# A change to a kernel

A Trainium2 kernel in raw Bass. Each change is traced through the code before it is run; then its result is given, and at the end why.

## The inputs

From the reference program:

~~~python
D_MODEL = 1024
BATCH = 1
SEQ = 512
DEPTH = 1
PLE_DIM = 256
D_MIX = D_MODEL
CONV_WIDTH = D_MIX // 2
CONV_HEADS = 8
POOL_WIDTH = D_MIX - CONV_WIDTH
POOL_WINDOWS = (2, 4, 8, 16)
POOL_GROUP = POOL_WIDTH // len(POOL_WINDOWS)
IN_PROJ_WIDTH = 3 * CONV_WIDTH + POOL_WIDTH
CONV_K = 3
PEER_HEADS = 8
PEER_QDIM = 256
PEER_HALF = PEER_QDIM // 2
N_KEYS = 128
N_EXPERTS = N_KEYS * N_KEYS
PEER_TOPK = 16
TOKEN_BLOCK = 128
EPS = 1e-6
DEPTH_2 = 2
CTX_LEN = 256
GRID_W = 64
N_MIXERS = 3
ROPE_BASE = 10000.0
BLOCK = 128
A_HEADS = 16
A_KV_HEADS = 4
A_GROUP = A_HEADS // A_KV_HEADS
A_HEAD_DIM = D_MODEL // A_HEADS
A_WIDTH = A_HEADS * A_HEAD_DIM
A_KV_WIDTH = A_KV_HEADS * A_HEAD_DIM
A_IN = 2 * A_WIDTH + 2 * A_KV_WIDTH
WINDOW = 128
B_HEADS = 16
B_NOPE = 64
B_ROPE = 32
B_V = 64
B_Q_LORA = D_MODEL // 2
B_KV_LORA = D_MODEL // 4
B_WIDTH = B_HEADS * B_V
B_IN = B_Q_LORA + B_KV_LORA + B_ROPE + B_WIDTH
C_INNER = 2 * D_MODEL
C_HEAD_DIM = 64
C_HEADS = C_INNER // C_HEAD_DIM
def setup_inputs(seed=0):
    out = dict(first_inputs(seed))
    for name, value in second_inputs(seed + 1).items():
        if name != "x":
            out[name + "_2"] = value
    return out
def setup_inputs(seed=0):
    import zlib
    import numpy as np
    out = dict(_drawn_inputs(seed))
    spreads = {}
    factors = {'g_ple': 7.696,
     'ctx_2': 3.675,
     'ada_b_2': 7.697,
     'norm_g_2': 8.0,
     'a_sink_2': 8.0,
     'b_q_norm_2': 8.0,
     'b_w_uq_2': 3.58,
     'b_kv_norm_2': 8.0}
    for name, (base, spread) in spreads.items():
        noise = np.random.default_rng([zlib.crc32(name.encode()), seed]).standard_normal(out[name].shape)
        drawn = base * np.exp(spread * noise) if base else spread * noise
        out[name] = __import__('jax').numpy.asarray(drawn.astype(out[name].dtype))
    for name, factor in factors.items():
        out[name] = (out[name] * factor).astype(out[name].dtype)
    return out
~~~

## The kernel

This version passes the check below. Parts that the changes do not touch are left out, as marked.

~~~python
import math
from collections import Counter
import numpy as np
import concourse.bass as bass
from concourse import mybir
from concourse.alu_op_type import AluOpType as ALU
F32 = mybir.dt.float32
F32R = mybir.dt.float32r
U32 = mybir.dt.uint32
AF = mybir.ActivationFunctionType
AX = mybir.AxisListType
P = 128
T = 512
NT = T // P
C = 256
TC = T + C
D = 1024
KC = D // P
# ... lines 19 to 29 left out
PICKED = P
# ... lines 31 to 37 left out
QUAD = 4
# ... lines 39 to 44 left out
UNITS = dict(w_in=16, w_o=8, w_q=16, up=KEYS, down=KEYS, ple=8, a_k=2, a_v=2, a_gate=8, a_q=8, a_out=8,
             b_kv=2, b_kr=1, b_q=4, b_gate=8, b_out=8)
# ... lines 47 to 50 left out
    at, out = 0, {}
# ... lines 52 to 55 left out
VEC, N_VEC = columns(VECTORS)
CON, N_CON = columns(CONSTANTS)
FIRST, N_UNITS = columns(UNITS)
def unit(name, n=0):
    return FIRST[name][0] + n
W_IN = [12, 13, 14, 15, 4, 8, 5, 9, 6, 10, 7, 11, 0, 1, 2, 3]
MIX_ORDER = [4, 5, 6, 7, 0, 1, 2, 3]
NORMS = {"mix": (KC, T, 0), "ffn": (KC, T, 4), "ple": (KC, T, 0), "a_ctx": (KC, C, 3), "a_x": (KC, T, 2),
# ... lines 64 to 70 stand in the diff
SQUARES += [(name, c) for c in range(6) for name in ("b_ctx", "b_x")]
SQUARES += [(name, c) for name in ("b_ctx", "b_x") for c in (6, 7)]
SQUARES += [("b_ckv_x", 0), ("b_ckv_x", 1), ("b_ckv_ctx", 0), ("b_ckv_ctx", 1)] + [("b_cq", c) for c in range(4)]
# ... lines 74 to 84 left out
    def tick(self, name, key, by=1):
        assert (name, key) not in self.value, (name, key)
        self.count[name] += by
        self.value[name, key] = self.count[name]
        return self.sem(name), by
    def at(self, name, key):
        value = self.known[name, key] if self.known else 1
        return self.sem(name), value
def write(nc, d, known):
    s = Signals(nc, known)
    tick, at = s.tick, s.at
    nc.alloc_sbuf_tensor("fence", [P, 92 * T], F32)
# ... lines 97 to 126 left out
    gathered = nc.alloc_sbuf_tensor("gathered", [P, T], F32)[:, :]
    fin_gain = nc.alloc_sbuf_tensor("fin_gain", [P, KC], F32)
    small = nc.alloc_sbuf_tensor("small", [P, 16, 8], F32)
    psum = nc.alloc_psum_tensor("psum", [P, 8 * T], F32)
    bank = [psum[:, b * T:(b + 1) * T] for b in range(8)]
    def V(name, col=0):
        first = VEC[name][0] + col
        return vec[:, first:first + 1]
    def K(name, rows=slice(0, P)):
        first, n = CON[name]
# ... lines 137 to 184 left out
    qr = [columns_at(8 * T + c * TC, TC) for c in range(5)] + [columns_at(72 * T + c * TC, TC) for c in range(2)] + [
        columns_at(88 * T, TC)]
    prob = [columns_at(first * T, 641) for first in (36, 38, 46, 90)]
    local_t = [[area(48, 4 * 3 * P), area(54, 4 * 3 * P)], [area(25, 4 * 3 * P), area(60, 4 * 3 * P)]]
    far_t = [[area(51, 2, TC), area(57, 2, TC)], [area(28, 2, TC), area(68, 2, TC)]]
    mask_r = rounded("mask_rounded", 24, T)
    SC = [psum[:, 0:2 * T], psum[:, 2 * T:4 * T]]
    PT = psum[:, 4 * T:6 * T]
    A_PT = [bank[4], bank[5]]
# ... lines 194 to 205 left out
    b_probt = [[area(first + 3 * half, TC // P, 2 * P) for half in range(2)] for first in (64, 10)]
    rope_rows = (slice(64, P), slice(0, 64))
    plain_rows = (slice(0, 64), slice(64, P))
# ... lines 209 to 215 stand in the diff
    def square_read(name, c):
        if name in GATHERED and c < KC - 1:
            return "gathered", (name, max(c, 1))
        return "norm_sum", (name, c)
    norm_src = {"mix": h, "ffn": h, "ple": h, "final": h, "a_x": h, "b_x": h, "out": h, "a_ctx": ctx, "b_ctx": ctx,
                "b_cq": cq, "b_ckv_x": ckv[:, :, 0:T], "b_ckv_ctx": ckv[:, :, T:TC]}
    norm_dst = norm_src | {"mix": xn, "ffn": xn, "ple": xn, "out": xn, "a_ctx": hc, "b_ctx": hc}
    def normed_at(name, c):
        return xn_a[:, c % 4, :] if name in ("a_x", "b_x") else norm_dst[name][:, c, :]
    def gain_of(name, c):
        of = {"mix": "g_mix", "ffn": "g_ffn", "ple": "g_ple", "final": "g_final", "out": "final_g", "b_cq": "q_norm",
# ... lines 227 to 229 left out
        if name == "a_x":
# ... lines 231 to 233 left out
    def shift_of(name, c):
        if name in ("mix", "ffn", "ple"):
            return None
        layer, j = "ab".index(name[0]), int(name.endswith("ctx"))
        return ada[:, layer, 0, c, j:j + 1]
    def norm_parts(name):
        return (ch, cl) if name.endswith("ctx") else (xh, xl)
    A_JOBS, B_JOBS = 16 * (TC // P), 16 * NT
    PROBS = 3
    def a_job(j):
        i, rest = divmod(j, 2 * (TC // P))
        return i, rest % 2, rest // 2
    def b_job(j):
# ... lines 247 to 253 stand in the diff
        return min(QUADS, n * QUADS // (KEYS - UNDER_ROUTER - LAST_UPS))
    ADA_AT = {}
    for name, n in [("w_in", n) for n in range(16)] + [("w_o", n) for n in range(8)] + [
            ("w_q", n // 3 * 2 + n % 3 // 2) for n in range(24)]:
        ADA_AT.setdefault(unit(name, n), []).append(len([j for js in ADA_AT.values() for j in js]))
# ... lines 259 to 293 left out
    def a_tiles(t):
        if t >= NT:
            return T, [4, 5]
        k0, k1 = max(0, t - 1), min(NT, t + 2)
        return T - (k1 - k0) * P, list(range(k0, k1)) + [4, 5]
    def tensor(PE):
# ... lines 300 to 309 left out
        def norm_sums(name):
            chunks = NORMS[name][0]
            for c in range(chunks):
                PE.wait_ge(*at("squared", (name, c)))
                sum_up(name, square(name, c), c == 0, c == chunks - 1).then_inc(*tick("norm_sum", (name, c)))
        def gathered_sums(name):
            chunks, width, _ = NORMS[name]
            PE.wait_ge(*at("gathered", (name, chunks - 2)))
            sum_up(name, sums[name][:, 0:width], True, False)
            PE.wait_ge(*at("squared", (name, chunks - 1)))
            sum_up(name, square(name, chunks - 1), False, True).then_inc(*tick("norm_sum", (name, chunks - 1)))
        def spread(name):
            part = NORMS[name][1] // 4
            if name == "mix":
                PE.wait_ge(*at("filled", "first"))
# ... lines 325 to 329 left out
        def chunk(u, b, k, parts, start, stop):
            w = u % 2
            if parts is not None:
                PE.wait_ge(*at("low", (parts, k)))
# ... lines 334 to 347 left out
        def dense(u, b, rh, rl, n, m, parts, ks, done, order=range(KC)):
            out, w = bank[b][0:m, 0:n], u % 2
            for k in order[:ks]:
                if parts is not None:
                    PE.wait_ge(*at("low", (parts, k)))
# ... lines 353 to 366 left out
        def on_context(u, b, m=P, parts=None):
            w = u % 2
            PE.wait_ge(*at("weights", u))
            for k in range(KC):
                if parts is not None:
                    PE.wait_ge(*at("low", (parts, k)))
# ... lines 373 to 416 left out
        for half in range(2):
# ... lines 418 to 421 left out
        def up_unit(i):
            if i >= 4:
                PE.wait_ge(*at("gelued", i - 4))
            elif i == 0:
                PE.wait_ge(*at("normed", ("ffn", KC - 1)))
# ... lines 427 to 494 left out
        norm_sums("ple")
# ... lines 496 to 500 left out
        spread("ple")
        on_x_pair(unit("ple"), (0, 1), "ple")
        for n in range(2, KC):
# ... lines 504 to 510 stand in the diff
        def rope(key, dst, b, rows, rot):
            PE.matmul(bank[b][0:rows, 0:T], rot, dst[0:rows, 0:T], start=True, stop=True).then_inc(
                *tick("rotated", key))
        on_context(unit("a_k"), 0, parts="a_ctx")
        PE.wait_ge(*at("gathered", ("a_x", KC - 2)))
        sum_up("a_x", sums["a_x"], True, False)
        PE.wait_ge(*at("gathered", ("final", KC - 2)))
        sum_up("a_x", sums["final"], False, False)
        sum_up("final", sums["final"], True, False)
        PE.wait_ge(*at("squared", ("a_x", KC - 1)))
        sum_up("a_x", square("a_x", KC - 1), False, False)
        PE.wait_ge(*at("squared", ("final", KC - 1)))
        sum_up("a_x", square("final", KC - 1), False, True).then_inc(*tick("norm_sum", ("a_x", KC - 1)))
        sum_up("final", square("final", KC - 1), False, True).then_inc(*tick("norm_sum", ("final", KC - 1)))
# ... lines 525 to 534 left out
        PE.wait_ge(*at("rooted", "final"))
        on_context(unit("a_v", 1), 3)
        PE.wait_ge(*at("roped", ("k", 0)))
# ... lines 538 to 550 left out
        for n in range(KC):
# ... lines 552 to 558 left out
            elif n == 2:
                PE.wait_ge(*at("vt", 1))
            elif n == 3:
                PE.wait_ge(*at("roped", ("k", 1)))
# ... lines 563 to 565 left out
        def q_rope(i):
            PE.wait_ge(*at("qr", i))
            rope(("q", i), qr[i], 2 * (i % 4), P, K("rot_a"))
        for i in range(8):
            if i < 4:
                PE.wait_ge(*at("a_silu", 4 + i))
                PE.wait_ge(*at("a_gate_ctx", 4 + i))
            else:
                PE.wait_ge(*at("roped", ("q", i - 4)))
# ... lines 575 to 581 stand in the diff
            lo, tiles = a_tiles(t)
            both = [(SC[half], slice(64 * half, 64 * half + 64)) for half in range(2)]
# ... lines 584 to 592 stand in the diff
            if t < NT:
                first = tiles[0]
                for sc, rows in both:
# ... lines 596 to 601 stand in the diff
                        cut = mask_r[:, 0:3 * P].rearrange("p (n c) -> p n c", c=P)[:, 0:3:2, :]
                    elif sides == [2]:
                        out, cut = sc[:, T - P:T], mask_r[:, 2 * P:3 * P]
                    else:
                        out, cut = sc[:, lo:lo + P], mask_r[:, 0:P]
# ... lines 607 to 620 stand in the diff
            PE.wait_ge(*at("normed", (key, j)))
            if j:
                PE.wait_ge(*at("prob_t", (key, j - 1)))
# ... lines 624 to 626 left out
        def a_weigh(i, piece):
            if piece == 0:
                for half in range(2):
                    PE.wait_ge(*at("prob_t", ("a", 12 * i + 6 + half)))
                if i:
                    PE.wait_ge(*at("a_gated", (i - 1, 1)))
            elif piece == 6:
                for half in range(2):
                    PE.wait_ge(*at("prob_t", ("a", 12 * i + 10 + half)))
                PE.wait_ge(*at("a_gated", (i, 0)))
            for half in range(2):
                kv = 2 * (i % 2) + half
                rows = slice(64 * half, 64 * half + 64)
                local, far = local_t[i % 2][half], far_t[i % 2][half]
                if piece < 2 or piece >= 6:
                    j = piece % 2
                    v = vt[:, 4 + j, kv * 64:(kv + 1) * 64]
                    if piece < 2:
                        last = PE.matmul(bank[6][rows, :], v, far[:, j, 0:T], start=j == 0, stop=False)
                    else:
                        last = PE.matmul(bank[6][rows, 0:C], v, far[:, j, T:TC], start=j == 0, stop=j == 1)
                else:
                    j = piece - 2
                    t0, t1 = max(0, j - 1), min(NT, j + 2)
                    cols = local[:, j * 3 * P + (t0 - j + 1) * P:j * 3 * P + (t1 - j + 1) * P]
                    last = PE.matmul(bank[6][rows, t0 * P:t1 * P], vt[:, j, kv * 64:(kv + 1) * 64], cols, start=False,
                                     stop=j == 3)
# ... lines 654 to 659 stand in the diff
                a_scores(j + 2)
            back, pieces = A_PIECES.get(t, (0, ()))
            if i >= back:
# ... lines 663 to 669 stand in the diff
            if n >= 3:
                PE.wait_ge(*at("a_out", n - 3))
            elif n < 2:
                PE.wait_ge(*at("exped", ("a", A_JOBS - 2 + n)))
            else:
                PE.wait_ge(*at("prob_t", ("a", A_JOBS - 1)))
# ... lines 676 to 680 left out
        for k in range(KC):
            if k == KC // 2:
                gathered_sums("b_ctx")
            chunk(unit("a_out", 6), 0, k, None, k == 0, k == KC - 1)
        spread("b_ctx")
# ... lines 686 to 707 left out
        for n in range(KC):
            if n < 4:
                PE.wait_ge(*at("cq", n))
            elif n == 4:
                PE.wait_ge(*at("roped", ("kr", 1)))
# ... lines 713 to 729 left out
        def project(pair, step):
            w = pair % 2
            if step == 0:
                PE.wait_ge(*at(f"pair{w}_loaded", pair))
                if pair:
                    PE.wait_ge(*at("qh", (pair - 1, 1)))
                    PE.wait_ge(*at("roped", ("qh", pair - 1, 1)))
# ... lines 737 to 747 left out
            else:
                i = step - 2
                if i:
                    PE.wait_ge(*at("qh", (pair, 0)))
                    PE.wait_ge(*at("roped", ("qh", pair, 0)))
# ... lines 753 to 757 left out
        def b_scores(j):
# ... lines 759 to 765 left out
            if t == 0:
                PE.wait_ge(*at("qh", (pair, half)))
                PE.wait_ge(*at("roped", ("qh", pair, half)))
# ... lines 769 to 771 left out
        def b_weigh(pair, two, piece):
            if piece == 0:
                PE.wait_ge(*at("prob_t", ("b", 8 * pair + 4 * two + 3)))
# ... lines 775 to 797 left out
        for piece in range(6):
            b_weigh(7, 1, piece)
        for n in range(KC):
# ... lines 801 to 803 left out
            elif n == 0:
                PE.wait_ge(*at("exped", ("b", B_JOBS - 1)))
                PE.wait_ge(*at("prob_t", ("b", B_JOBS - 1)))
# ... lines 807 to 811 left out
    def scalar(ACT):
        ACT.wait_ge(*at("filled", "eps"))
        def high_weights(u):
            if u >= N_UNITS:
                return
            ACT.wait_ge(*at(f"slot{u % RING}_loaded", u))
            if u >= 2:
                ACT.wait_ge(*at("unit", u - 2))
            ACT.activation(wh[u % 2], slots[u % RING], AF.Copy).then_inc(*tick("weights_high", u))
# ... lines 821 to 827 left out
        def root(name):
            chunks, width, b = NORMS[name]
            ACT.wait_ge(*at("norm_sum", (name, chunks - 1)))
# ... lines 831 to 836 left out
        def highs(name):
            for c in range(NORMS[name][0]):
                high = norm_parts(name)[0][:, c, :]
                ACT.wait_ge(*at("normed", (name, c)))
                if shift_of(name, c) is None:
                    ACT.activation(high, normed_at(name, c), AF.Copy).then_inc(*tick("high", (name, c)))
                else:
                    ACT.activation(high, normed_at(name, c), AF.Identity, bias=shift_of(name, c)).then_inc(
# ... lines 845 to 847 left out
        def high_part(name, k, src, high):
            ACT.activation(high, src, AF.Copy).then_inc(*tick("high", (name, k)))
# ... lines 850 to 858 left out
        for n in range(16):
# ... lines 860 to 865 left out
            if n % 2 == 0 and n < 12:
                ACT.wait_ge(*at("unit", u))
                ACT.activation(up[:, n, PAD:PAD + T] if n < 4 else z[:, (n - 4) // 2, :], bank[n % 4], AF.Copy).then_inc(
                    *tick(*taken(n)))
            if n % 2 == 0 and 6 <= n <= 12:
                c = (n - 6) // 2
                ACT.wait_ge(*at("z", c))
                ACT.activation(mix[:, c, :], z[:, c, :], AF.Copy, scale=V("conv_w", 4 + c)).then_inc(*tick("conv0", c))
        for g in range(4):
            ACT.wait_ge(*at("pool_sum", g))
            ACT.activation(mix[:, 4 + g, :], bank[4 + g], AF.Copy, scale=V("pool_scale", g)).then_inc(
# ... lines 877 to 893 left out
        for n in range(16):
# ... lines 895 to 897 left out
            if n % 2 == 0:
                ACT.wait_ge(*at("unit", u))
                ACT.activation(q[:, n, :], bank[n % 4], AF.Copy).then_inc(*tick("q_a", n))
# ... lines 901 to 925 left out
        for half in range(2):
            ACT.wait_ge(*at("x_turned", half))
            ACT.activation(x_rows[0:PICKED, half * T:(half + 1) * T], bank[6 + half][0:PICKED, :], AF.Copy).then_inc(
# ... lines 929 to 944 left out
        def stage_gates(i):
# ... lines 946 to 949 left out
            ACT.activation(stage[half % 2][:, :, where * QUAD:(where + 1) * QUAD],
                           bank[i % 4].rearrange("p (j k) -> p k j", j=QUAD), AF.Copy).then_inc(*tick("staged", i))
# ... lines 952 to 959 left out
        for a in range(3):
            ACT.wait_ge(*at("turned", a))
            ACT.activation(entry[a][:, PICKED:T], bank[a][:, PICKED:T], AF.Copy).then_inc(*tick("entered", a))
# ... lines 963 to 972 left out
        def hidden_high(e):
# ... lines 974 to 976 left out
            ACT.activation(hh[:, e % DOWN_RING, :], hidden[:, e % HID_RING, :], AF.Copy).then_inc(
# ... lines 978 to 988 left out
        for c in range(KC):
            ACT.wait_ge(*at("peer_added", c))
            square_chunk("ple", c)
        high_weights(unit("ple", 1))
        root("ple")
        highs("ple")
        def square_final(c):
            ACT.wait_ge(*at("ple_added", c))
            square_chunk("a_x", c)
# ... lines 998 to 1009 stand in the diff
                    square_chunk("a_ctx", c)
            elif n == 2:
                root("a_ctx")
                square_final(0)
                square_final(1)
            elif n == 3:
                highs("a_ctx")
# ... lines 1017 to 1020 left out
        high_weights(unit("a_k", 1))
        root("a_x")
        root("final")
        highs("a_x")
        for p in range(2):
# ... lines 1026 to 1029 left out
            ACT.activation(kt[:, p, 0:T], bank[(1, 5)[p]], AF.Copy).then_inc(*tick("kt", p))
        for p in range(2):
# ... lines 1032 to 1034 left out
            ACT.activation(v_rows[p][:, 0:T], bank[(2, 0)[p]], AF.Copy).then_inc(*tick("v_rows", p))
        def v_evict(p):
            ACT.wait_ge(*at("v_turned", p))
            ACT.activation(vt[:, :, p * P:(p + 1) * P], PT[:, 0:TC].rearrange("p (t v) -> p t v", v=P), AF.Copy).then_inc(
# ... lines 1039 to 1053 left out
        for i in range(8):
            u = unit("a_q", i)
            high_weights(u + 1)
# ... lines 1057 to 1059 left out
            ACT.activation(qr[i][:, 0:T], bank[2 * (i % 4)], AF.Copy, scale=A_SCALE).then_inc(*tick("qr", i))
        ACT.activation(mask_r[:, 3 * P:4 * P], K("ident"), AF.Copy)
        ACT.activation(mask_r[:, 0:3 * P], K("mask"), AF.Copy).then_inc(*tick("mask_r", 0))
# ... lines 1063 to 1068 left out
                           accum_out=sm[:, 2:3]).then_inc(*tick("exped", (key, j)))
        def a_exponents(j):
            exponents("a", j, prob, a_tiles(a_job(j)[2])[0], SINK + 1, j // 2 * 2 - 4)
# ... lines 1072 to 1078 stand in the diff
                if t == 0 and i >= 2:
                    ACT.wait_ge(*at("weighed", ("a", i - 2, 1)))
            if near:
                first = tiles[0] * 2 * P + (t + 1) * P
                where = local[:, first:first + near * 2 * P].rearrange("p (n c) -> p n c", c=2 * P)[:, :, 0:P]
# ... lines 1084 to 1090 stand in the diff
            last.then_inc(*tick("prob_t", ("a", j)))
        a_exponents(0)
        a_exponents(1)
# ... lines 1094 to 1105 left out
        for n in range(6):
            high_weights(unit("a_out", n) + 1)
            if n:
                ACT.wait_ge(*at("a_out", n - 1))
                square_chunk("b_ctx", n - 1)
                square_chunk("b_x", n - 1)
        high_weights(unit("a_out", 7))
        ACT.wait_ge(*at("a_out", 5))
        square_chunk("b_ctx", 5)
        square_chunk("b_x", 5)
        for c in (6, 7):
# ... lines 1117 to 1129 stand in the diff
            u = unit("b_kv", n)
            if n:
                high_weights(u + 1)
            ACT.wait_ge(*at("unit", u))
            ACT.activation(ckv[:, n, 0:T], bank[(0, 4)[n]], AF.Copy).then_inc(*tick("ckv", n))
        u = unit("b_kr")
        high_weights(u + 1)
# ... lines 1137 to 1140 left out
        for i in range(2):
            ACT.activation(kh[0][:, i, 0:T], bank[2], AF.Copy).then_inc(*tick("kr_x", i))
        for n in range(4):
            u = unit("b_q", n)
            high_weights(u + 1)
            ACT.wait_ge(*at("unit", u))
            ACT.activation(cq[:, n, :], bank[B_BANKS[n]], AF.Copy).then_inc(*tick("cq", n))
# ... lines 1148 to 1170 left out
        for n in range(2 * (TC // P)):
            t, half = divmod(n, 2)
            ACT.wait_ge(*at("v_up", n))
            ACT.activation(vp[:, t, half * T:(half + 1) * T], bank[B_BANKS[n % 8]], AF.Copy).then_inc(*tick("vp", n))
        def project(pair, step):
            k, q = kh[pair % 2], qh[pair % 2]
            if step < 2:
# ... lines 1178 to 1182 left out
                ACT.activation(k[64:P, 1, cols], bank[7][64:P, 0:n], AF.Copy).then_inc(*tick("k_head", (pair, step)))
# ... lines 1184 to 1190 left out
        def b_turn(j):
# ... lines 1192 to 1195 left out
            ACT.activation(b_probt[t // 2][half][:, :, t % 2 * P:(t % 2 + 1) * P],
                           PT[:, 0:TC].rearrange("p (n c) -> p n c", c=P), AF.Copy).then_inc(*tick("prob_t", ("b", j)))
# ... lines 1198 to 1221 left out
    def vector(DVE):
        DVE.wait_ge(*at("vec_loaded", 0))
        def low_weights(u):
            if u >= N_UNITS:
                return
            DVE.wait_ge(*at("weights_high", u))
            DVE.tensor_tensor(wl[u % 2], slots[u % RING], wh[u % 2].bitcast(F32), ALU.subtract).then_inc(
                *tick("weights", u))
        def invert(name):
            width = NORMS[name][1]
            one = inverse[name][:, 0:width // 4 if name in SPREAD else width]
            DVE.wait_ge(*at("rooted", name))
            DVE.reciprocal(one, one).then_inc(*tick("rstd", name))
            if name in SPREAD:
                DVE.wait_ge(*at("spread", name))
            else:
                DVE.wait_ge(*at("rstd", name))
        def normalise_chunk(name, c):
            by = bank[SPREAD[name]] if name in SPREAD else inverse[name]
# ... lines 1241 to 1261 stand in the diff
        def step(key, inst):
            inst.then_inc(*tick("step", key))
            DVE.wait_ge(*at("step", key))
# ... lines 1265 to 1274 left out
        low_weights(unit("w_in"))
        low_weights(unit("w_in", 1))
        norm("mix")
        DVE.wait_ge(*at("cond", 0))
        for n in range(16):
# ... lines 1280 to 1291 left out
            elif n >= 8 and n % 2 == 0:
# ... lines 1293 to 1297 left out
                DVE.scalar_tensor_tensor(y[:, 0:T - 1], z[:, c, 1:T], V("conv_w", 8 + c), y[:, 0:T - 1],
                                         ALU.mult, ALU.add).then_inc(*tick("conv2", c))
# ... lines 1300 to 1308 left out
        for n in range(8):
# ... lines 1310 to 1313 left out
            DVE.tensor_tensor(h[:, n, :], bank[n % 4], h[:, n, :], ALU.add).then_inc(*tick("mixed_in", n))
# ... lines 1315 to 1326 left out
        def finish_gates(job):
# ... lines 1328 to 1332 left out
            DVE.tensor_tensor(gate[:, t, cols].rearrange("p (n k) -> p n k", k=TOPK), e,
                              tot.rearrange("p (t o) -> p t o", o=1).to_broadcast([P, NT, TOPK]), ALU.mult).then_inc(
                                  *tick("gated", job))
            DVE.wait_ge(*at("gated", job))
        def route(job):
# ... lines 1338 to 1387 left out
            DVE.tensor_tensor(ex[job % 2], top, top[:, :, 0:1].to_broadcast([P, NT, TOPK]), ALU.subtract).then_inc(
# ... lines 1389 to 1405 left out
        def use_row(j):
# ... lines 1407 to 1426 left out
            else:
                DVE.wait_ge(*at("row_used", ROWS.index(("v", entry - 1))))
                DVE.scalar_tensor_tensor(row_acc, one, weight_of, row_acc, ALU.mult, ALU.add).then_inc(
# ... lines 1430 to 1438 left out
        def one_hots(i):
            b = i % 4
            first = PICKED + i * QUAD
# ... lines 1442 to 1466 left out
        def hidden_low(e):
            DVE.wait_ge(*at("weighted", e))
            DVE.wait_ge(*at("hidden_high", e))
            DVE.tensor_tensor(hl[:, e % DOWN_RING, :], hidden[:, e % HID_RING, :],
                              hh[:, e % DOWN_RING, :].bitcast(F32), ALU.subtract).then_inc(*tick("hidden_low", e))
# ... lines 1472 to 1481 left out
        for n in range(KC):
            DVE.wait_ge(*at("summed_down", n))
            DVE.tensor_tensor(h[:, n, :], bank[n], h[:, n, :], ALU.add).then_inc(*tick("peer_added", n))
        DVE.wait_ge(*at("ada_used", (47, 1)))
        biased = ada_v.rearrange("p (a j) -> p a j", j=2)
        step("biased", DVE.tensor_tensor(biased, biased, ada_b.rearrange("p (a o) -> p a o", o=1).to_broadcast([P, 48, 2]),
                                         ALU.add))
        ng = vec[:, VEC["norm_g"][0]:VEC["norm_g"][0] + 16].rearrange("p (l c) -> p l c", c=KC)
        for j in range(2):
            for layer in range(2):
                gain = ada[:, layer, 1, :, j]
                DVE.scalar_tensor_tensor(gain, gain, 1.0, ng[:, layer, :], ALU.add, ALU.mult).then_inc(
                    *tick("gains", (j, layer)))
        DVE.wait_ge(*at("gains", (0, 0)))
        first = VEC["g_final"][0]
        step("fin_gain", DVE.tensor_tensor(fin_gain[:, :], ada[:, 0, 1, :, 0], vec[:, first:first + KC], ALU.mult))
        sinks = vec[:, VEC["sink"][0]:VEC["sink"][0] + 16]
        DVE.wait_ge(*at("peer_added", 7))
# ... lines 1500 to 1514 stand in the diff
        def rope(key, dst, b, rows, cos, sin, rotated=None):
            DVE.wait_ge(*at("rotated", rotated or key))
            DVE.tensor_tensor(tmp[rows, 0:T], bank[b][rows, 0:T], sin, ALU.mult).then_inc(*tick("rope_sin", key))
            step(("rope_cos", key), DVE.tensor_tensor(dst[rows, 0:T], dst[rows, 0:T], cos, ALU.mult))
            DVE.tensor_tensor(dst[rows, 0:T], dst[rows, 0:T], tmp[rows, 0:T], ALU.add).then_inc(*tick("roped", key))
            DVE.wait_ge(*at("roped", key))
        def context_sum(u, b, dst, rows=slice(0, P)):
            DVE.wait_ge(*at("unit_ctx", u))
            return DVE.tensor_reduce(dst, bank[b][rows, :].rearrange("p (a c) -> p c a", a=2), AX.X, ALU.add)
        def a_rope(key, dst, b):
            rope(key, dst, b, slice(0, P), K("cos_a"), K("sin_a"))
        for p in range(2):
            context_sum(unit("a_k", p), (0, 4)[p], kt[:, p, T:TC]).then_inc(*tick("kt_ctx", p))
        low_weights(unit("a_v", 0))
        a_rope(("k", 0), kt[:, 0, :], 6)
        low_weights(unit("a_v", 1))
        context_sum(unit("a_v", 0), 7, v_rows[0][:, T:TC]).then_inc(*tick("v_rows_ctx", 0))
        a_rope(("k", 1), kt[:, 1, :], 6)
        low_weights(unit("a_gate"))
        context_sum(unit("a_v", 1), 3, v_rows[1][:, T:TC]).then_inc(*tick("v_rows_ctx", 1))
        invert("final")
        for n in range(KC):
            u = unit("a_gate", n)
            low_weights(u + 1)
            normalise_chunk("final", n)
            context_sum(u, 2 * (n % 4) + 1, a_go[:, n, T:TC]).then_inc(*tick("a_gate_ctx", n))
        for i in range(8):
            u = unit("a_q", i)
            low_weights(u + 1)
            if i:
                a_rope(("q", i - 1), qr[i - 1], 2 * ((i - 1) % 4))
# ... lines 1546 to 1552 stand in the diff
            DVE.wait_ge(*at("scored", (key, j if scored is None else scored)))
            if sink is not None:
                step(("sunk", j), DVE.tensor_copy(sc[:, SINK:SINK + 1], sinks[:, sink:sink + 1]))
# ... lines 1556 to 1560 left out
            DVE.tensor_scalar(pr[:, 0:n], pr[:, 0:n], sm[:, 3:4], None, ALU.mult).then_inc(*tick("normed", (key, j)))
        def a_maxima(j):
            i, half, t = a_job(j)
            maxima("a", j, a_tiles(t)[0], SINK + 1, (i // 2) * 4 + 2 * (i % 2) + half if t == 0 else None,
                   j // 2 * 2)
        def a_normalise(j):
            normalise("a", j, prob, TC - a_tiles(a_job(j)[2])[0])
        def a_gates(i, part):
            chunk = (i % 2) * 4 + i // 2
            where, n = (slice(0, T), T) if part == 0 else (slice(T, TC), C)
            go = a_go[:, chunk, where]
            DVE.wait_ge(*at("weighed", ("a", i, part)))
# ... lines 1573 to 1584 stand in the diff
        a_gates(7, 0)
        a_gates(7, 1)
        DVE.wait_ge(*at("a_gated", (7, 1)))
        for k in range(KC):
            low_part("a_go_ctx", k, a_go[:, k, T:TC], ch[:, k, :], cl[:, k, :])
        for k in range(KC):
            low_part("a_go_x", k, a_go[:, k, 0:T], xh[:, k, :], xl[:, k, :])
        def context_out(n, b):
            gain = ada[:, 0, 2, n, 1:2]
            DVE.wait_ge(*at("unit_ctx", unit("a_out", n)))
            step(("a_ctx_out", n), DVE.scalar_tensor_tensor(ctx[:, n, :], bank[b][:, 0:C], gain, ctx[:, n, :],
                                                            ALU.mult, ALU.add))
            DVE.scalar_tensor_tensor(ctx[:, n, :], bank[b][:, C:2 * C], gain, ctx[:, n, :],
                                     ALU.mult, ALU.add).then_inc(*tick("a_ctx_out", n))
        def x_out(n, b):
            DVE.wait_ge(*at("unit", unit("a_out", n)))
            DVE.scalar_tensor_tensor(h[:, n, :], bank[b], ada[:, 0, 2, n, 0:1], h[:, n, :], ALU.mult, ALU.add).then_inc(
                *tick("a_out", n))
        for n in range(6):
            low_weights(unit("a_out", n) + 1)
            context_out(n, 2 * (n % 3) + 1)
            x_out(n, 2 * (n % 3))
        low_weights(unit("a_out", 7))
        context_out(6, 1)
# ... lines 1609 to 1616 stand in the diff
        norm("b_x")
        for n in range(2):
            context_sum(unit("b_kv", n), (1, 5)[n], ckv[:, n, T:TC]).then_inc(*tick("ckv_ctx", n))
        low_weights(unit("b_kr"))
        u = unit("b_kr")
        low_weights(u + 1)
        for i in range(2):
            context_sum(u, 3, kh[0][:, i, T:TC]).then_inc(*tick("kr_ctx", i))
        low_weights(unit("b_q", 1))
# ... lines 1626 to 1674 left out
        for n in range(KC):
# ... lines 1676 to 1678 left out
            DVE.scalar_tensor_tensor(h[:, n, :], bank[b], ada[:, 1, 2, n, 0:1], h[:, n, :], ALU.mult, ALU.add).then_inc(
# ... lines 1680 to 1682 left out
    def gpsimd(POOL):
# ... lines 1684 to 1690 left out
        last.then_inc(*tick("filled", "first"))
        POOL.wait_ge(*at("filled", "first"))
        def gather(name, c):
            total = sums[name][:, 0:NORMS[name][1]]
            if c == 0:
                return
            if c == 1:
                POOL.wait_ge(*at("squared", (name, 0)))
            else:
                POOL.wait_ge(*at("gathered", (name, c - 1)))
            POOL.wait_ge(*at("squared", (name, c)))
            POOL.tensor_tensor(total, square(name, 0) if c == 1 else total, square(name, c), ALU.add).then_inc(
                *tick("gathered", (name, c)))
# ... lines 1704 to 1707 left out
        for g, w in enumerate(POOL_WINDOWS):
            POOL.wait_ge(*at(*taken(g)))
            src, span, have = up[:, g, :], 1, T + 2 * PAD
            while span < w:
                dst = win[int(math.log2(span)) % 2]
                have -= span
                POOL.tensor_tensor(dst[:, 0:have], src[:, 0:have], src[:, span:span + have], ALU.add).then_inc(
# ... lines 1715 to 1721 left out
            POOL.tensor_tensor(pooled[:, g, :], pooled[:, g, :], up[:, g, PAD:PAD + T], ALU.subtract).then_inc(
# ... lines 1723 to 1733 left out
        for i in range(UNDER_ROUTER + 1):
            u = unit("up", i) + 1
            POOL.wait_ge(*at("weights_high", u))
            POOL.tensor_tensor(wl[u % 2], slots[u % RING], wh[u % 2].bitcast(F32), ALU.subtract).then_inc(
# ... lines 1738 to 1741 left out
                fetch_row(i - JOB_UNIT[2] - 1)
            for row in FETCH_AT.get(i, []):
                fetch_row(row + ROW_RING)
# ... lines 1745 to 1750 stand in the diff
        for c in range(6):
            gather("b_ctx", c)
            gather("b_x", c)
        gather("b_ctx", 6)
        gather("b_x", 6)
        for c in range(KC - 1):
            gather("out", c)
    def sync(SP):
        def load_unit(u):
            if RING <= u < N_UNITS:
                SP.wait_ge(*low_done(u - RING))
            if unit("down") <= u < unit("ple"):
# ... lines 1763 to 1865 left out
    for half in range(2):
# ... lines 1867 to 1873 left out
        at = CON[name][0]
# ... lines 1875 to 1888 left out
    both = np.concatenate([signed, cos, cos, signed]).astype(np.float32)
# ... lines 1890 to 1933 left out
    con, inv_count, both = constants()
# ... lines 1935 to 1956 left out
~~~

## The check

Each version is built for the chip and then run in the instruction-level simulator with its race detector on. The run must end, and the outputs must be finite and agree with the reference within bounds. A version can fail by a data race, a semaphore race, a deadlock, NaN or inf, wrong values, a read of memory that it has not written, or a refusal by the build. The simulator fills memory that was never written with NaN and refuses most reads of bytes that still belong to an earlier tile.

## Change 1, to the kernel above

~~~diff
--- before.py
+++ after.py
@@ -64,7 +64,7 @@
          "final": (KC, T, 3), "b_ctx": (KC, C, 7), "b_x": (KC, T, 6), "b_ckv_x": (2, T, 4), "b_ckv_ctx": (2, C, 3),
          "b_cq": (4, T, 2), "out": (KC, T, 1)}
 SPLIT_NORMS = ("mix", "ffn", "ple", "a_x", "a_ctx", "b_x", "b_ctx")
-GATHERED = ("ffn", "a_x", "final", "b_x", "b_ctx", "out")
+GATHERED = ("ffn", "a_ctx", "a_x", "final", "b_x", "b_ctx", "out")
 SPREAD = {"mix": 4, "ffn": 4, "ple": 2, "a_x": 2, "b_x": 6, "b_ctx": 7, "out": 1}
 SQUARES = [(name, c) for name in ("mix", "ffn", "ple", "a_ctx") for c in range(KC)]
 SQUARES += [(name, c) for c in range(KC) for name in ("a_x", "final")]
@@ -209,7 +209,7 @@
     xn_a = area(11, 4, T)
     rstd_2 = area(91, T)
     gathered_2 = area(10, T)
-    sums = {name: gathered_2 if name in ("final", "b_ctx") else gathered for name in GATHERED}
+    sums = {name: gathered_2 if name in ("a_ctx", "final", "b_ctx") else gathered for name in GATHERED}
     inverse = {name: rstd_2 if name in ("a_ctx", "final", "b_ctx", "b_ckv_ctx") else rstd for name in NORMS}
     def square(name, c):
         return squares[SQUARES.index((name, c)) % SQUARE_RING][:, 0:NORMS[name][1]]
@@ -247,7 +247,7 @@
         pair, rest = divmod(j, 2 * NT)
         return pair, rest % 2, rest // 2
     B_BANKS = [6, 7, 1, 5, 0, 4, 3, 2]
-    A_PIECES = {5: (0, (0, 1)), 0: (1, (2, 3)), 1: (1, (4, 5)), 2: (1, (6, 7))}
+    A_PIECES = {0: (1, (0, 1)), 1: (1, (2, 3)), 2: (1, (4, 5)), 4: (1, (6, 7))}
     B_PIECES = [0, 2, 2, 2]
     STEP_AT = {0: 0, 1: 1, 2: 2, 4: 3}
     def quads_before(n):
@@ -504,7 +504,7 @@
             PE.wait_ge(*at("sigmoid", n - 2))
             on_x(unit("ple", n), n % 2)
             if n == 2:
-                norm_sums("a_ctx")
+                gathered_sums("a_ctx")
             if n >= 4:
                 PE.wait_ge(*at("ple_gated", n - 4))
                 embed(n)
@@ -575,7 +575,6 @@
             on_both(unit("a_q", i), 2 * (i % 4), 2 * (i % 4) + 1)
             if i:
                 q_rope(i - 1)
-        q_rope(7)
         def a_scores(j):
             i, _, t = a_job(j)
             p = i % 2
@@ -584,9 +583,10 @@
             if j:
                 PE.wait_ge(*at("exped", ("a", j - 2)))
                 PE.wait_ge(*at("exped", ("a", j - 1)))
-            else:
-                PE.wait_ge(*at("mask_r", 0))
-                for n in range(8):
+            if t == 0:
+                PE.wait_ge(*at("roped", ("q", i)))
+            if j == 0:
+                for n in (4, 5):
                     PE.wait_ge(*at("roped", ("q", n)))
             for sc, rows in both:
                 last = PE.matmul(sc[:, T:TC], qr[i][rows, t * P:(t + 1) * P], kt[rows, p, T:TC], start=True, stop=True)
@@ -596,6 +596,8 @@
                     PE.matmul(sc[:, lo:T], qr[i][rows, t * P:(t + 1) * P], kt[rows, p, first * P:(tiles[-3] + 1) * P],
                               start=True, stop=False)
                 sides = [0] * (t > 0) + [2] * (t < NT - 1)
+                if j == 0:
+                    PE.wait_ge(*at("mask_r", 0))
                 for sc, rows in both:
                     if len(sides) == 2:
                         out = sc[:, lo:T].rearrange("p (n c) -> p n c", c=P)[:, 0:3:2, :]
@@ -607,14 +609,21 @@
                     last = PE.matmul(out, mask_r[:, 3 * P:4 * P], cut, start=False, stop=True)
             last.then_inc(*tick("scored", ("a", j)))
         def a_turn(j):
-            n = len(a_tiles(a_job(j)[2])[1])
-            if j:
+            t = a_job(j)[2]
+            n, first = len(a_tiles(t)[1]), 2 * (t == NT + 1)
+            if j and t == NT + 1:
+                PE.wait_ge(*at("prob_t", ("a", j - 4)))
+                PE.wait_ge(*at("prob_t", ("a", j - 3)))
+            elif j:
                 PE.wait_ge(*at("prob_t", ("a", j - 2)))
                 PE.wait_ge(*at("prob_t", ("a", j - 1)))
+            else:
+                PE.wait_ge(*at("roped", ("q", 6)))
+                PE.wait_ge(*at("roped", ("q", 7)))
             for half in range(2):
                 PE.wait_ge(*at("normed", ("a", j + half)))
                 for b in range(n):
-                    out = A_PT[half][:, b * P:(b + 1) * P] if b < 4 else bank[7][:, half * P:(half + 1) * P]
+                    out = A_PT[half][:, (first + b) * P:(first + b + 1) * P] if b < 4 else bank[7][:, half * P:(half + 1) * P]
                     last = PE.transpose(out, prob[(j + half) % 4][:, b * P:(b + 1) * P], K("ident"))
             last.then_inc(*tick("prob_turned", ("a", j)))
         def turn(key, j, probs, n):
@@ -654,6 +663,7 @@
             if piece in (5, 7):
                 last.then_inc(*tick("weighed", ("a", i, piece // 7)))
         a_scores(0)
+        q_rope(7)
         for j in range(0, A_JOBS, 2):
             i, _, t = a_job(j)
             if j + 2 < A_JOBS:
@@ -663,7 +673,7 @@
                 for piece in pieces:
                     a_weigh(i - back, piece)
             a_turn(j)
-        for piece in range(2, 8):
+        for piece in range(8):
             a_weigh(7, piece)
         PE.wait_ge(*at("a_gated", (7, 1)))
         for n in range(6):
@@ -998,12 +1008,12 @@
             square_chunk("final", c)
         for n in range(KC):
             u = unit("ple", n)
-            if n:
-                high_weights(u + 1)
             if n >= 2:
                 ACT.wait_ge(*at("ple_added", n - 2))
             ACT.wait_ge(*at("unit", u))
             ACT.activation(sig[n % 2], bank[n % 2], AF.Sigmoid).then_inc(*tick("sigmoid", n))
+            if n < KC - 1:
+                high_weights(u + 2)
             if n == 1:
                 ACT.wait_ge(*at("ctx_loaded", 0))
                 for c in range(KC):
@@ -1072,7 +1082,7 @@
         def a_turn(j):
             i, half, t = a_job(j)
             lo, tiles = a_tiles(t)
-            near = len(tiles) - 2
+            near, at_col = len(tiles) - 2, 2 * P * (t == NT + 1)
             local, far, pt = local_t[i % 2][half], far_t[i % 2][half], A_PT[half]
             if half == 0:
                 ACT.wait_ge(*at("prob_turned", ("a", j)))
@@ -1084,7 +1094,8 @@
                 ACT.activation(where, pt[:, 0:near * P].rearrange("p (n c) -> p n c", c=P), AF.Copy)
             there = far[:, :, t * P:(t + 1) * P]
             if near < 3:
-                last = ACT.activation(there, pt[:, near * P:(near + 2) * P].rearrange("p (n c) -> p n c", c=P), AF.Copy)
+                first = near * P + at_col
+                last = ACT.activation(there, pt[:, first:first + 2 * P].rearrange("p (n c) -> p n c", c=P), AF.Copy)
             else:
                 ACT.activation(there[:, 0, :], pt[:, 3 * P:4 * P], AF.Copy)
                 last = ACT.activation(there[:, 1, :], bank[7][:, half * P:(half + 1) * P], AF.Copy)
@@ -1117,13 +1128,13 @@
             ACT.wait_ge(*at("a_ctx_out", c))
             square_chunk("b_ctx", c)
         root("b_ctx")
+        high_weights(unit("b_kv"))
         highs("b_ctx")
+        high_weights(unit("b_kv", 1))
         ACT.wait_ge(*at("a_out", 6))
         square_chunk("b_x", 6)
-        high_weights(unit("b_kv"))
         ACT.wait_ge(*at("a_out", 7))
         square_chunk("b_x", 7)
-        high_weights(unit("b_kv", 1))
         root("b_x")
         highs("b_x")
         for n in range(2):
@@ -1241,21 +1252,21 @@
             DVE.scalar_tensor_tensor(normed_at(name, c), norm_src[name][:, c, :], gain_of(name, c),
                                      by[:, 0:NORMS[name][1]], ALU.mult, ALU.mult).then_inc(
                                          *tick("normed", (name, c)))
+        def norm_low(name, c):
+            high, low = (x[:, c, :] for x in norm_parts(name))
+            shift = shift_of(name, c)
+            DVE.wait_ge(*at("high", (name, c)))
+            DVE.scalar_tensor_tensor(low, normed_at(name, c), 0.0 if shift is None else shift, high.bitcast(F32),
+                                     ALU.add, ALU.subtract).then_inc(*tick("low", (name, c)))
         def norm(name):
-            def low_part(c):
-                high, low = (x[:, c, :] for x in norm_parts(name))
-                shift = shift_of(name, c)
-                DVE.wait_ge(*at("high", (name, c)))
-                DVE.scalar_tensor_tensor(low, normed_at(name, c), 0.0 if shift is None else shift, high.bitcast(F32),
-                                         ALU.add, ALU.subtract).then_inc(*tick("low", (name, c)))
             invert(name)
             chunks = NORMS[name][0]
             for c in range(chunks):
                 normalise_chunk(name, c)
                 if name in SPLIT_NORMS and c:
-                    low_part(c - 1)
+                    norm_low(name, c - 1)
             if name in SPLIT_NORMS:
-                low_part(chunks - 1)
+                norm_low(name, chunks - 1)
         def low_part(name, k, src, high, low):
             DVE.wait_ge(*at("high", (name, k)))
             DVE.tensor_tensor(low, src, high.bitcast(F32), ALU.subtract).then_inc(*tick("low", (name, k)))
@@ -1500,15 +1511,20 @@
         low_weights(unit("ple", 1))
         norm("ple")
         for n in range(KC):
-            if n:
-                low_weights(unit("ple", n) + 1)
             DVE.wait_ge(*at("sigmoid", n))
             DVE.wait_ge(*at("embedded", n))
             DVE.tensor_tensor(sig[n % 2], sig[n % 2], bank[4 + n % 4], ALU.mult).then_inc(*tick("ple_gated", n))
             DVE.wait_ge(*at("ple_gated", n))
             DVE.tensor_tensor(h[:, n, :], h[:, n, :], sig[n % 2], ALU.add).then_inc(*tick("ple_added", n))
+            if n < KC - 1:
+                low_weights(unit("ple", n) + 2)
             if n == 2:
-                norm("a_ctx")
+                invert("a_ctx")
+                for c in range(KC):
+                    normalise_chunk("a_ctx", c)
+            elif n == 3:
+                for c in range(KC):
+                    norm_low("a_ctx", c)
         DVE.wait_ge(*at("ple_added", 7))
         low_weights(unit("a_k", 1))
         norm("a_x")
@@ -1546,7 +1562,6 @@
             context_sum(u, 2 * (i % 4) + 1, qr[i][:, T:TC]).then_inc(*tick("qr_ctx_sum", i))
             DVE.wait_ge(*at("qr_ctx_sum", i))
             DVE.tensor_scalar(qr[i][:, T:TC], qr[i][:, T:TC], A_SCALE, None, ALU.mult).then_inc(*tick("qr_ctx", i))
-        a_rope(("q", 7), qr[7], 6)
         DVE.wait_ge(*at("a_silu_ctx", 7))
         def maxima(key, j, lo, hi, sink=None, scored=None):
             sc, sm = SC[j % 2], small[:, j % 16, :]
@@ -1573,12 +1588,13 @@
             DVE.tensor_tensor(go, bank[6][:, 0:n], go, ALU.mult).then_inc(*tick("a_gated", (i, part)))
         a_maxima(0)
         a_maxima(1)
+        a_rope(("q", 7), qr[7], 6)
         for j in range(0, A_JOBS, 2):
             i, _, t = a_job(j)
             a_normalise(j)
             a_normalise(j + 1)
-            if i and t in (2, 3):
-                a_gates(i - 1, t - 2)
+            if i and t in (3, 5):
+                a_gates(i - 1, t // 5)
             if j + 2 < A_JOBS:
                 a_maxima(j + 2)
                 a_maxima(j + 3)
@@ -1609,8 +1625,8 @@
         context_out(7, 3)
         DVE.wait_ge(*at("a_ctx_out", 7))
         norm("b_ctx")
+        low_weights(unit("b_kv"))
         x_out(6, 0)
-        low_weights(unit("b_kv"))
         x_out(7, 2)
         low_weights(unit("b_kv", 1))
         DVE.wait_ge(*at("a_out", 7))
@@ -1745,6 +1761,8 @@
         for kind, n in ROW_STEPS[JOBS:]:
             for j in ROWS_AT[kind, n]:
                 fetch_row(j + ROW_RING)
+        for c in range(KC - 1):
+            gather("a_ctx", c)
         for c in range(KC - 1):
             gather("a_x", c)
             gather("final", c)
~~~

### Trace

1. The hunks in order.
- `GATHERED` gains "a_ctx"; `sums["a_ctx"]` is `gathered_2 = area(10, T)`, shared with "final" and "b_ctx".
- `A_PIECES`: head i-1 is weighed at t = 0, 1, 2, 4 of head i (bank 6).
- PE: `gathered_sums("a_ctx")` into bank 3; `q_rope(7)` (bank 6) after `a_scores(0)`; new waits in `a_scores`; `a_turn` at t = 5 writes columns 256:512 of banks 4 and 5; the tail weighs pieces 0 to 7.
- ACT: ple `high_weights(u + 2)` after the sigmoid; `at_col` at t = 5; b_kv highs earlier.
- DVE: `norm_low` lifted out; ple `low_weights` moved; "a_ctx" norm split over n = 2 and 3; `a_rope(("q", 7))` after the first maxima; gates at t = 3, 5; `low_weights(b_kv)` earlier.
- POOL: `gather("a_ctx", c)` for c = 0..6.

2. Deadlock around "a_ctx"? POOL gathers need only the a_ctx squares, which ACT makes at n = 1. `square_read` now gives ("gathered", (name, max(c, 1))) for c < 7, ticked for c = 1..6. PE, after unit ple2, waits gathered 6 and squared 7. ACT before those squares: sigmoid 1 and `high_weights(ple3)`, which waits unit ple1. Unit ple2 needs `low_weights(ple2)`, at DVE n = 0, after `high_weights(ple2)` at ACT n = 0, waiting unit ple0. Every wait points backwards. The square ring size and `square_chunk` are left out.

3. Does the first a_ctx write of `gathered_2` meet an earlier user? It follows squared ("a_ctx", 1), after sigmoid 1. The old first write, gather ("final", 1), came after ple_added 1, about one step later. Other users of area 10 in that window are not among the printed lines.

4. Is PE's read of `gathered_2` for a_ctx done before gather ("final", 1) overwrites it? PE reads with `sum_up(name, sums[name][:, 0:width], True, False)` and ticks norm_sum ("a_ctx", 7) on the next matmul; the Trainium skill, PSUM page, states matmuls complete in program order. ACT at n == 2 runs `root("a_ctx")`, which waits that tick, then `square_final(0)`, `square_final(1)`. POOL's gather ("final", 1) waits squared ("final", 0) and ("final", 1). The root wait closes it.

5. The split norm. ACT `highs("a_ctx")` at n = 3 waits normed, made by DVE at n = 2. ACT before it: sigmoid 3, `high_weights(ple5)` waiting unit ple3, which needs low ple3 from DVE n = 1. DVE n = 3: `low_weights(ple5)`, then `norm_low` waiting high c. PE unit ple5 waits only for lows already issued. `hc` is a full eight-chunk destination (`normed_at` rings only a_x and b_x), so late lows read their own chunk. At n = 6, u + 2 is `a_k` 0, as the old n = 7 gave with u + 1. The set of units is unchanged.

6. `a_scores(0)` before `q_rope(7)`. It writes banks 0 to 3 and waits roped q0, q4, q5. Last users: i = 4 banks 0, 1; i = 5 banks 2, 3. On DVE, `context_sum` for i = 5 on bank 3 is followed by `DVE.wait_ge(*at("qr_ctx_sum", i))`, and rope q5 comes in trip 6, so roped q5 covers banks 0 to 3. Do the scores read finished `qr[0][:, T:TC]` at t = 4? qr_ctx 0 is written in DVE trip 0, many waited instructions before rope q5. For i = 7, the qr_ctx 7 write precedes maxima and rope q7, and t == 0 waits roped (q, 7). `mask_r` is waited just before its first matmul.

7. Order at the start of attention. PE: scores 0, `q_rope(7)` (waits qr 7), scores 2 (waits exped 0, 1), `a_turn(0)`. DVE: maxima 0, 1, rope q7 (needs rotated q7, already issued), normalise 0, 1. No cycle. The rotation writes bank 6 after ACT's read, by `PE.wait_ge(*at("qr", i))`. `a_turn(0)` writes banks 4, 5 after roped q6 and q7; bank 7's context sum for i = 7 precedes rope q7. Bank 6 is next written by `a_weigh(0, 0)` at j = 12, after `a_turn(0)`'s wait.

8. Weigh schedule for head i-1, j = 12i + 2t. Piece 0 at t = 0 waits prob_t 12(i-1)+6, +7, and a_gated (i-2, 1), made at DVE j = 12(i-1)+10. Piece 5 at t = 2 ticks part 0; DVE gates at t = 3 (3 // 5 = 0) before maxima of t = 4 jobs. PE at t = 3 issues scores for t = 4, at t = 4 scores for t = 5 (waiting exped of t = 4, after DVE's gate), then piece 6 waiting a_gated (i-1, 0). DVE t = 5 waits weighed part 1, from PE t = 4. ACT at head i+1, t = 0 waits weighed (i-1, 1), already issued. Tail: pieces 0..7 with `a_gates(7, 0)`, `(7, 1)`; a_gated (6, 1) comes at j = 94. All waits can be met.

9. `a_turn` at t = 5, e.g. j = 10. PE waits prob_t 6 and 7 (t = 3) only, and writes `A_PT[half][:, 256:512]`. ACT's copy for t = 4 (j = 8, 9) reads `pt[:, 0:256]` of the same banks 4 and 5. The columns are disjoint, the bank and all quadrants the same. Does anything order PE's turn 10 after ACT's turn 8? PE waits normed 10, which follows exped 10. ACT's loop (lines 1094 to 1105) is left out; the printed prelude runs exponents 0 and 1 ahead of it, and PE issues scores(j+2) before turn(j). exped 10 is therefore not shown to follow prob_t 8, whose completion the dropped waits j-2, j-1 used to secure. With the printed lines, no wait of PE covers prob_t 8 or 9 before the writes. The Trainium skill, PSUM page, states that a TensorE write and a ScalarE read on one bank and quadrant collide even at disjoint columns. This is an unordered same-bank pair from head 0 on.

10. Byte ordering of step 9: turn 12 waits prob_t 10, 11 and writes columns 0:512; ACT's reads for 8, 9 precede those ticks on the same counter, so the bytes themselves are ordered. ACT's `at_col` = 256 with near = 0 matches `first` = 2. Values are right if the bank pair is tolerated.

11. b_kv highs. `high_weights(b_kv)` waits unit a_out 6, issued before `spread("b_ctx")`. `high_weights(b_kv, 1)` waits unit a_out 7, and sits after `highs("b_ctx")`; PE lines 686 to 707 are left out, so whether unit 7 needs anything later on ACT is not shown. DVE's `low_weights(b_kv)` follows `norm("b_ctx")`, whose highs now follow high b_kv, which needs only unit 6.

12. Weighing. Steps 2 to 8 close by quoted waits. The one open fault is step 9: PE transposes into banks 4 and 5 with no printed wait on ACT's copies out of those banks. It overlaps no bytes, so a pass stays possible, but a bank conflict at j = 10 is the likeliest first failure. Forecast: data race.

Verdict before the run: it fails with a data race (chance of passing: 42 in 100).

### Result

The version failed with a data race.

~~~text
PsumBankConflict: PSUM bank conflict (core 0): PE WRITE(psum) and the earlier Activation READ(psum) both use PSUM bank 4, partitions 0-31, and nothing orders them: the earlier instruction is Activation instruction #1164 and engine PE is only synchronized with Activation instructions through #1163.
Prior Instruction I-17439 : ACT Activation wait:S[prob_turned]>=5 out=[dt.float32@arena_49_set+26624:[[47104, 128], [768, 2], [1, 128]]] in=[dt.float32@psum_set+2048:[[4096, 128], [1, 256]], 0, 1, 0] func=ActivationFunctionType.Copy  update:S[prob_t]++1
Current Instruction I-11467 :  PE Matmult wait:S[normed]>=59 out=[dt.float32@psum_set+2304:[[4096, 128], [1, 128]]] in=[dt.float32@con_set:[[2944, 128], [1, 128]], dt.float32@arena_49_set+23552:[[47104, 128], [1, 128]]] start_tensor_calc=True stop_tensor_calc=True is_transpose=True tile_size=(128, 128) tile_position=(0, 0) 
~~~

## Trying a fix

Step 9 found it: `normed` >= 59 is turn 10, whose write at psum+2304 is column 256 of bank 4, and `prob_turned` >= 5 is Activation #1164, copying turn 8 from psum+2048. Bank 5 has the same slip. Free bank 7 keeps the change's short wait.

~~~diff
--- before.py
+++ after.py
@@ -611,5 +611,5 @@
         def a_turn(j):
             t = a_job(j)[2]
-            n, first = len(a_tiles(t)[1]), 2 * (t == NT + 1)
+            n = len(a_tiles(t)[1])
             if j and t == NT + 1:
                 PE.wait_ge(*at("prob_t", ("a", j - 4)))
@@ -624,5 +624,8 @@
                 PE.wait_ge(*at("normed", ("a", j + half)))
                 for b in range(n):
-                    out = A_PT[half][:, (first + b) * P:(first + b + 1) * P] if b < 4 else bank[7][:, half * P:(half + 1) * P]
+                    if t == NT + 1:
+                        out = bank[7][:, (2 * half + b) * P:(2 * half + b + 1) * P]
+                    else:
+                        out = A_PT[half][:, b * P:(b + 1) * P] if b < 4 else bank[7][:, half * P:(half + 1) * P]
                     last = PE.transpose(out, prob[(j + half) % 4][:, b * P:(b + 1) * P], K("ident"))
             last.then_inc(*tick("prob_turned", ("a", j)))
@@ -1083,6 +1086,7 @@
             i, half, t = a_job(j)
             lo, tiles = a_tiles(t)
-            near, at_col = len(tiles) - 2, 2 * P * (t == NT + 1)
-            local, far, pt = local_t[i % 2][half], far_t[i % 2][half], A_PT[half]
+            near, at_col = len(tiles) - 2, 2 * P * half * (t == NT + 1)
+            local, far = local_t[i % 2][half], far_t[i % 2][half]
+            pt = bank[7] if t == NT + 1 else A_PT[half]
             if half == 0:
                 ACT.wait_ge(*at("prob_turned", ("a", j)))
~~~

Bank 7 was last read by the copies of t = 2, `prob_t` j-6 and j-5, which the waits on j-4 and j-3 cover. The next head uses bank 7 only at t = 1, behind the copies of t = 0, and `a_out` waits for the last `prob_t` before `b_ctx` sums there. Four 128-column blocks exactly fill the bank. The remaining risk is a fault past head 0, or in the earlier b_kv highs, that this conflict hid; a pass is likelier. Chance of passing: 77 in 100.

The patched version passed the check.

The passing run confirms the cause: with the t = 5 transposes in bank 7, the check finds no conflict. The patch cures it and gives up only the place in banks 4 and 5; the short wait on `j - 4` and `j - 3` stays. It was not run on a chip. The forecast's "only at t = 1" is false: the next head's transposes use bank 7 at t = 1, 2 and 5.

## Why change 1 failed

The deciding rule is in the message and in the Trainium skill, PSUM page, which agree: two engines on one bank and quadrant must be ordered, even at disjoint columns. Before the change, `a_turn` waited for `prob_t` `j - 2` and `j - 1` at t = 5 too.

On a chip (not run), that page says an overlap in time raises `PSUM_COLLISION` with status 1004 and mostly corrupts the reader's data.

The trace in hindsight. Step 9 decided it, with the right turn, banks, columns and rule.

False words:
- Step 5, "PE unit ple5 waits only for lows already issued": PE also waits for `sigmoid` `n - 2`, here 3, before that unit; this tick comes earlier on ACT, so no deadlock follows.
- Step 11, "needs only unit 6": `high_weights` also waits for `slot{u % RING}_loaded`.
- Step 12, "Steps 2 to 8 close by quoted waits": step 3 quotes no closing wait and rests on left-out lines.

Steps 2, 9 and 11 also leaned on left-out lines. The message settles step 9's doubt about ACT's order: PE was not synchronized with the t = 4 copy. It also settles step 12's "a pass stays possible": disjoint columns did not help. The patched version leaves the a_ctx and b_kv changes in place, so the doubts of steps 3 and 11 raised no fault in the simulator.

To carry over. When a change relaxes a TensorE wait by moving its output to other columns of the same PSUM bank, check that every ScalarE or VectorE access, read or write, to that bank and quadrant is still ordered against the TensorE write, by that wait or by another chain. Another bank or quadrant removes this reason for the wait, provided the accesses of its own users on other engines are ordered against the write; other columns do not.
